# A change to a kernel

A Trainium2 kernel in Tile. Each change is traced through the code before it is run; then its result is given, and at the end why.

## The inputs

From the reference program:

~~~python
D_MODEL = 1024
BATCH = 1
SEQ = 512
DEPTH = 2
HEAD_DIM = 64
SWA_Q_HEADS = 8
SWA_KV_HEADS = 2
WINDOW = 128
BLOCK = 128
DIFF_HEADS = 4
DIFF_QK_DIM = 64
DIFF_V_DIM = 2 * DIFF_QK_DIM
D_FF = ((8 * D_MODEL // 3 + 127) // 128) * 128
CONV_WIDTH = 3
ROPE_THETA = 10000.0
EPS = 1e-6
NEG = -1e30
SWA_Q = SWA_Q_HEADS * HEAD_DIM
SWA_KV = SWA_KV_HEADS * HEAD_DIM
DIFF_Q = DIFF_HEADS * 2 * DIFF_QK_DIM
DIFF_V = DIFF_HEADS * DIFF_V_DIM
IN_COLS = SWA_Q + 2 * SWA_KV + 2 * DIFF_Q + DIFF_V
MIX_WIDTH = SWA_Q + DIFF_V
kernel_name = "hybrid_swa_sink_diffattn_convglu"
_drawn_inputs = setup_inputs
def setup_inputs(seed: int = 0) -> dict:
    key = jax.random.key(seed)
    ks = jax.random.split(key, 20)
    f32 = jnp.float32
    nrm = lambda k, shp, sc: jax.random.normal(k, shp, f32) * sc
    L = DEPTH
    return {
        "x": nrm(ks[0], (BATCH, SEQ, D_MODEL), 1.0),
        "g_attn": 1.0 + nrm(ks[1], (L, D_MODEL), 0.02),
        "w_in": nrm(ks[2], (L, D_MODEL, IN_COLS), D_MODEL ** -0.5),
        "qn_a": 1.0 + nrm(ks[3], (L, HEAD_DIM), 0.02),
        "kn_a": 1.0 + nrm(ks[4], (L, HEAD_DIM), 0.02),
        "sink": nrm(ks[5], (L, SWA_Q_HEADS), 0.5),
        "qn_b": 1.0 + nrm(ks[6], (L, DIFF_QK_DIM), 0.02),
        "kn_b": 1.0 + nrm(ks[7], (L, DIFF_QK_DIM), 0.02),
        "lq1": nrm(ks[8], (L, DIFF_QK_DIM), 0.1),
        "lk1": nrm(ks[9], (L, DIFF_QK_DIM), 0.1),
        "lq2": nrm(ks[10], (L, DIFF_QK_DIM), 0.1),
        "lk2": nrm(ks[11], (L, DIFF_QK_DIM), 0.1),
        "subln": 1.0 + nrm(ks[12], (L, DIFF_V_DIM), 0.02),
        "w_out": nrm(ks[13], (L, MIX_WIDTH, D_MODEL), MIX_WIDTH ** -0.5),
        "g_ffn": 1.0 + nrm(ks[14], (L, D_MODEL), 0.02),
        "w_up": nrm(ks[15], (L, D_MODEL, 2 * D_FF), D_MODEL ** -0.5),
        "conv_w": nrm(ks[16], (L, CONV_WIDTH, D_FF), CONV_WIDTH ** -0.5),
        "conv_b": nrm(ks[17], (L, D_FF), 0.02),
        "w_down": nrm(ks[18], (L, D_FF, D_MODEL), D_FF ** -0.5),
    }
def setup_inputs(seed=0):
    import zlib
    import numpy as np
    out = dict(_drawn_inputs(seed))
    spreads = {}
    factors = {'qn_a': 8.0,
     'kn_a': 8.0,
     'sink': 8.0,
     'qn_b': 4.513,
     'kn_b': 4.176,
     'lq1': 4.022,
     'lk2': 3.483,
     'subln': 4.042,
     'g_ffn': 3.007,
     'conv_b': 4.45}
    for name, (base, spread) in spreads.items():
        noise = np.random.default_rng([zlib.crc32(name.encode()), seed]).standard_normal(out[name].shape)
        drawn = base * np.exp(spread * noise) if base else spread * noise
        out[name] = __import__('jax').numpy.asarray(drawn.astype(out[name].dtype))
    for name, factor in factors.items():
        out[name] = (out[name] * factor).astype(out[name].dtype)
    return out
~~~

## The kernel

This version passes the check below. Parts that the changes do not touch are left out, as marked.

~~~python
import math
from contextlib import ExitStack
import numpy as np
import concourse.bass as bass
import concourse.tile as tile
from concourse import mybir
from concourse._compat import with_exitstack
F32 = mybir.dt.float32
F32R = mybir.dt.float32r
AF = mybir.ActivationFunctionType
ALU = mybir.AluOpType
AX = mybir.AxisListType.X
P = 128
S = 512
D = 1024
NK = D // P
NT = S // P
DEPTH = 2
HD = 64
D_FF = 2816
NF = D_FF // P
EPS = 1e-6
NEG = -1e30
FF_PARTS = ((0, 12), (12, 22))
CHUNKS = ("akv", "aq0", "aq1", "bv0", "bq0", "bk0", "bv1", "bq1", "bk1")
CW = 256
ATT = 92.0
AHEAD = 3
LAG = 2
RP = 7
YP = 3
SMP = 12
EARLY_IN = 4
FIRST_SQ = 4
N_COL = NK + NK + 3 * NF + NF + 1
N_ROW = 4 * HD + 8 + 4 * HD
# ... lines 37 to 53 left out
):
    nc = tc.nc
    PSUM = bass.MemoryType.PSUM
    const = ctx.enter_context(tc.tile_pool(name="const", bufs=1))
    sb = ctx.enter_context(tc.tile_pool(name="sb", bufs=1))
    ps = ctx.enter_context(tc.tile_pool(name="ps", bufs=1, space=PSUM))
    def pair(name):
        return sb.tile([P, 2, S], F32R, tag="pair", bufs=8, name=name)
    def keep(name):
        return sb.tile([P, 2, S], F32R, tag="keep", bufs=10, name=name)
    def hid(name, part):
        return sb.tile([P, S], F32R, tag=f"hid{part}", bufs=NK, name=name)
    def prob(name):
        return sb.tile([P, S], F32R, tag="prob", bufs=6, name=name)
    def tmp(name, n=S):
        return sb.tile([P, n], F32, tag="tmp", bufs=7, name=name)
    def rp(name):
        return sb.tile([P, CW], F32, tag="rp", bufs=RP, name=name)
    def yp(name):
        return sb.tile([P, CW], F32, tag="yp", bufs=YP, name=name)
    def small(name, n):
        return sb.tile([P, n], F32, tag="small", bufs=28, name=name)
    def smp(name, n):
        return sb.tile([P, n], F32, tag="smp", bufs=SMP, name=name)
    def mm(name):
        return ps.tile([P, S], F32, tag="mm", bufs=2, name=name)
    def at(name):
        return ps.tile([P, S], F32, tag="at", bufs=4, name=name)
    def accum(name):
        return ps.tile([P, S], F32, tag="acc", bufs=1, name=name)
    def tq(name):
        return ps.tile([P, S], F32, tag="tq", bufs=1, name=name)
    cyc = {"i": 0}
    def wide(name):
        cyc["i"] += 1
        return (mm, at, at)[cyc["i"] % 3](name)
    def run(gen):
        for _ in gen:
            pass
    def chain(*gens):
        for g in gens:
            yield from g
    def weave(*tracks):
        live = [[g, total, 0.0, None] for g, total in tracks]
        while live:
            free = [v for v in live if v[3] is None or v[3]()]
            tr = min(free, key=lambda v: v[2] / v[1])
            try:
                step = next(tr[0])
                tr[3] = step if callable(step) else None
                if tr[3] is None:
                    tr[2] += step
            except StopIteration:
                live.remove(tr)
    x_sb = [const.tile([P, S], F32, name=f"x{k}") for k in range(NK)]
    x_v = xT.rearrange("(k p) s -> p k s", p=P)
    out_v = out.rearrange("(k p) s -> p k s", p=P)
    ident = const.tile([P, P], F32, name="ident")
    cols = const.tile([P, DEPTH, N_COL], F32, name="cols")
    rope_sb = const.tile([P, 2, NT, HD], F32, name="rope_sb")
    mask_sb = const.tile([P, 3 * P], F32, name="mask_sb")
    ones = const.tile([P, 1], F32, name="ones")
    nhalf = const.tile([P, 1], F32, name="nhalf")
# ... lines 117 to 132 left out
        for pi, (f0, f1) in enumerate(FF_PARTS):
# ... lines 134 to 141 left out
    def emit_unit():
        i = state["emitted"]
        src, (k, n), kind = units[i]
        raw = sb.tile([P, k, n], F32, tag="wr", bufs=2, name=f"wr{i}")
        hi = sb.tile([P, k, n], F32R, tag="wh", bufs=3, name=f"wh{i}")
        lo = sb.tile([P, k, n], F32R, tag="wl", bufs=3, name=f"wl{i}")
# ... lines 148 to 154 left out
    def next_unit():
        while state["emitted"] < min(len(units), state["used"] + 1 + AHEAD):
            emit_unit()
        u = ready[state["used"]]
        state["used"] += 1
        return u
    def mm3(acc, a, b, start, stop):
        nc.tensor.matmul(acc, lhsT=a[0], rhs=b[0], start=start, stop=False)
        nc.tensor.matmul(acc, lhsT=a[0], rhs=b[1], start=False, stop=False)
        nc.tensor.matmul(acc, lhsT=a[1], rhs=b[0], start=False, stop=stop)
    class Norm:
        def __init__(self, l, base, name):
            self.l, self.base, self.name = l, base, name
            self.first = l == 0 and base == 0
            self.x = []
            self.hi = [None] * NK
            self.lo = [None] * NK
            self.part = [sb.tile([P, S], F32, tag="sum", bufs=1, name=f"{name}_sum")]
        def add(self, k, x):
            g = cols[:, self.l, self.base + k:self.base + k + 1]
            self.hi[k] = hid(f"{self.name}_h{k}", 0)
            self.lo[k] = hid(f"{self.name}_l{k}", 1)
            nc.scalar.activation(self.hi[k], x, AF.Copy, scale=g)
            nc.vector.scalar_tensor_tensor(out=self.lo[k], in0=x, scalar=g, in1=self.hi[k],
                                           op0=ALU.mult, op1=ALU.subtract)
            self.x.append(x)
        def square(self, k):
            if self.first and k == FIRST_SQ:
                self.part.append(tmp(f"{self.name}_sum2"))
            sq = self.part[-1] if k == 0 or self.first and k == FIRST_SQ else tmp(f"{self.name}_q{k}")
            if self.first and k < FIRST_SQ:
                nc.gpsimd.tensor_tensor(out=sq, in0=self.x[k], in1=self.x[k], op=ALU.mult)
            else:
                nc.scalar.activation(sq, self.x[k], AF.Square)
            if sq is not self.part[-1]:
                eng = nc.vector if self.first and k >= FIRST_SQ else nc.gpsimd
                eng.tensor_tensor(out=self.part[-1], in0=self.part[-1], in1=sq, op=ALU.add)
# ... lines 192 to 203 left out
    def rsqrt(o, i):
        nc.gpsimd.tensor_tensor(out=o, in0=i, in1=nhalf.broadcast_to([P, i.shape[1]]), op=ALU.pow)
    def split_out(hi, lo, src):
        nc.scalar.copy(hi, src)
        nc.vector.tensor_tensor(out=lo, in0=src, in1=hi, op=ALU.subtract)
    warm = const.tile([P, 1], F32, name="warm")
    nc.scalar.activation(warm, ones, AF.Copy, scale=ones)
# ... lines 211 to 225 left out
    for l in range(depth):
        lam_init = 0.8 - 0.6 * math.exp(-0.3 * l)
        rows = sb.tile([P, N_ROW], F32, tag="rows", bufs=1, name=f"rows{l}")
        nc.sync.dma_start(rows, row_par[l:l + 1, :].partition_broadcast(P))
        tabs = [None] * 4
        def make_tabs(which):
            for i in which:
                tabs[i] = sb.tile([P, 2, NT, HD], F32, tag=f"tab{i}", bufs=1, name=f"tab{l}_{i}")
# ... lines 234 to 244 left out
        sink = rows[:, 256:264]
        nsink = sb.tile([P, 8], F32, tag="nsink", bufs=2, name=f"nsink{l}")
# ... lines 247 to 255 left out
        nlam = sb.tile([P, 1], F32, tag="nlam", bufs=2, name=f"nlam{l}")
# ... lines 257 to 261 left out
        h_in = norm
        def project(name, done, alloc):
            w = [next_unit(), next_unit()]
            for t in range(NT):
                bank = alloc(f"pj{l}_{name}_{t}")
                for k in range(NK):
                    mm3(bank[:, :CW],
                        (h_in.hi[k][:, t * P:(t + 1) * P], h_in.lo[k][:, t * P:(t + 1) * P]),
                        (w[k // 4][0][:, k % 4, :], w[k // 4][1][:, k % 4, :]), k == 0, k == NK - 1)
                    if k % 4 == 3:
                        if k == NK - 1:
                            done(bank, t)
                        yield 1.3
        def qk_out(bank, t, n, tab, dst, nm, rq):
            nh = n // HD
            nm = f"{nm}{l}_{t}"
            if n == P:
                raw = bank
            else:
                raw = rp(f"raw_{nm}")
                nc.scalar.activation(raw, bank[:, :n], AF.Copy, scale=r_tok[:, t:t + 1])
            sq = rp(f"sq_{nm}")[:, :n]
            nc.scalar.activation(sq, raw, AF.Square)
            ss = smp(f"ss_{nm}", nh)
            nc.vector.tensor_reduce(out=ss, in_=sq.rearrange("p (h d) -> p h d", d=HD), axis=AX, op=ALU.add)
            sv = smp(f"sv_{nm}", nh)
            rv = raw.rearrange("p (h d) -> p h d", d=HD)
            if rq is None:
                nc.vector.tensor_scalar(out=sv, in0=ss, scalar1=1.0 / HD, scalar2=EPS, op0=ALU.mult, op1=ALU.add)
                rs = smp(f"rs_{nm}", nh)
                rsqrt(rs, sv)
                nc.vector.tensor_tensor(out=rv, in0=rv, in1=rs.unsqueeze(2).broadcast_to([P, nh, HD]), op=ALU.mult)
            else:
                nc.vector.tensor_scalar(out=sv, in0=ss, scalar1=EPS * HD, scalar2=None, op0=ALU.add)
                rsqrt(rq, sv)
            tb = sq
            sv_ = tab[:, 1, t].rearrange("p (two d) -> p two d", two=2).unsqueeze(1).broadcast_to([P, nh, 2, 32])
            (nc.vector if nm[1] == "a" else nc.gpsimd).tensor_tensor(out=tb.rearrange("p (h two d) -> p h two d", two=2, d=32),
                                    in0=raw.rearrange("p (h two d) -> p h two d", two=2, d=32)[:, :, ::-1, :],
                                    in1=sv_, op=ALU.mult)
            cv = tab[:, 0, t].unsqueeze(1).broadcast_to([P, nh, HD])
            nc.gpsimd.tensor_tensor(out=rv, in0=rv, in1=cv, op=ALU.mult)
            nc.gpsimd.tensor_tensor(out=raw, in0=raw, in1=tb, op=ALU.add)
            tr = tq(f"tr_{nm}")
            nb = n // P
            for b in range(nb):
                nc.tensor.transpose(tr[:, b * P:(b + 1) * P], raw[:, b * P:(b + 1) * P], ident)
            split_out(dst[0][:, :, t * P:(t + 1) * P] if nb > 1 else dst[0][:, t * P:(t + 1) * P],
                      dst[1][:, :, t * P:(t + 1) * P] if nb > 1 else dst[1][:, t * P:(t + 1) * P],
                      tr[:, :n].rearrange("p (b q) -> p b q", q=P) if nb > 1 else tr[:, :n])
        def v_out(src, hi, lo, t):
            nc.scalar.activation(hi, src, AF.Copy, scale=r_tok[:, t:t + 1])
            nc.vector.scalar_tensor_tensor(out=lo, in0=src, scalar=r_tok[:, t:t + 1], in1=hi,
                                           op0=ALU.mult, op1=ALU.subtract)
        ka_t, va_t = keep(f"ka{l}"), keep(f"va{l}")
        ka = (ka_t[:, 0], ka_t[:, 1])
        va = (va_t[:, 0], va_t[:, 1])
        def akv_done(bank, t):
            raw = rp(f"raw_kv{l}_{t}")
            nc.scalar.activation(raw, bank[:, :CW], AF.Copy, scale=r_tok[:, t:t + 1])
            split_out(va[0][:, t * P:(t + 1) * P], va[1][:, t * P:(t + 1) * P], raw[:, P:])
            qk_out(raw[:, :P], t, P, tabs[1], ka, "ka", None)
        run(project("akv", akv_done, at))
        rqa = sb.tile([P, NT, 4, 2], F32, tag="rqa", bufs=1, name=f"rqa{l}")
        rqb = sb.tile([P, NT, 4, 2], F32, tag="rqb", bufs=1, name=f"rqb{l}")
        qa = [(pair(f"qah{l}_{i}"), pair(f"qal{l}_{i}")) for i in range(2)]
        def proj_a(i, alloc):
            yield from project(f"aq{i}", lambda bank, t: qk_out(
                bank, t, CW, tabs[0], qa[i], f"qa{i}", rqa[:, t, 2 * i:2 * i + 2, :].rearrange("p a b -> p (a b)")), alloc)
        qk = {}
        banks = iter((mm, mm, at, at, at, at, mm, mm))
        run(proj_a(0, lambda name: next(banks)(name)))
        run(proj_a(1, lambda name: next(banks)(name)))
        y_hi = [None] * 8
        y_lo = [None] * 8
        ya = [(keep(f"yh{l}_{i}"), keep(f"yl{l}_{i}")) for i in range(2)]
        for i in range(4):
            y_hi[i], y_lo[i] = ya[i // 2][0][:, i % 2], ya[i // 2][1][:, i % 2]
        def a_scores(ip, qb):
            kb0, kb1 = max(qb - 1, 0), min(qb + 2, NT)
            n = (kb1 - kb0) * P
            m0 = (kb0 - qb + 1) * P
            nm = f"a{l}_{ip}_{qb}"
            q, k = qa[ip], ka
            mx = small(f"mx_{nm}", 4)
            so = []
            for i in range(2):
                sc = [at(f"sc_{nm}_{i}_{g}") for g in range(2)]
                for j, (u, v) in enumerate(((0, 0), (0, 1), (1, 0))):
                    for g in range(2):
                        rs = slice(g * HD, (g + 1) * HD)
                        nc.tensor.matmul(sc[g][:, :n], lhsT=q[u][rs, i, qb * P:(qb + 1) * P],
                                         rhs=k[v][rs, kb0 * P:kb1 * P], start=j == 0, stop=j == 2)
                for g in range(2):
                    s = tmp(f"so_{nm}_{i}_{g}")
                    nc.vector.tensor_tensor_reduce(out=s[:, :n], in0=sc[g][:, :n], in1=mask_sb[:, m0:m0 + n],
                                                   op0=ALU.add, op1=ALU.max, scale=1.0, scalar=-3.0e38,
                                                   accum_out=mx[:, 2 * i + g:2 * i + g + 1])
                    so.append(s)
                yield 1.0
            by_g = lambda v: v.rearrange("p (g i) -> p i g", g=2)[:, 2 * ip:2 * ip + 2, :]
            pairs = lambda v: v.rearrange("p (i g) -> p i g", g=2)
            rq = rqa[:, qb, 2 * ip:2 * ip + 2, :]
            ngm = small(f"ng_{nm}", 4)
            nc.vector.tensor_tensor(out=pairs(mx), in0=pairs(mx), in1=rq, op=ALU.mult)
            nc.vector.scalar_tensor_tensor(out=pairs(ngm), in0=pairs(mx), scalar=-1.0, in1=by_g(nsink),
                                           op0=ALU.mult, op1=ALU.min)
            dn = small(f"dn_{nm}", 4)
            nc.vector.tensor_tensor(out=pairs(dn), in0=pairs(ngm), in1=by_g(sink), op=ALU.add)
            es = small(f"es_{nm}", 4)
            nc.scalar.activation(es, dn, AF.Exp)
            ls = small(f"ls_{nm}", 4)
            for i in range(4):
                nc.scalar.activation(so[i][:, :n], so[i][:, :n], AF.Exp, bias=ngm[:, i:i + 1],
                                     scale=rqa[:, qb, 2 * ip + i // 2, i % 2:i % 2 + 1],
                                     accum_out=ls[:, i:i + 1])
            nc.vector.tensor_tensor(out=ls, in0=ls, in1=es, op=ALU.add)
            rl = small(f"rl_{nm}", 4)
            nc.vector.reciprocal(rl, ls)
            for i in range(4):
                nc.vector.tensor_scalar(out=so[i][:, :n], in0=so[i][:, :n], scalar1=rl[:, i:i + 1], scalar2=None,
                                        op0=ALU.mult)
            a_so[ip, qb] = so
        def a_values(ip, qb):
            kb0, kb1 = max(qb - 1, 0), min(qb + 2, NT)
            nkb = kb1 - kb0
            nm = f"a{l}_{ip}_{qb}"
            so = a_so.pop((ip, qb))
            pv = accum(f"pv_{nm}")
            pb = []
            for b in range(nkb):
                tr = at(f"pt_{nm}_{b}")
                for g in range(2):
                    for i in range(2):
                        o = (2 * g + i) * P
                        nc.tensor.transpose(tr[:, o:o + P], so[2 * i + g][:, b * P:(b + 1) * P], ident)
                ph = prob(f"ph_{nm}_{b}")
                pl = prob(f"pl_{nm}_{b}")
                split_out(ph, pl, tr)
                pb.append((ph, pl))
                yield 0.5
            for b in range(nkb):
                kb = kb0 + b
                mm3(pv, (va[0][:, kb * P:(kb + 1) * P], va[1][:, kb * P:(kb + 1) * P]), pb[b],
                    b == 0, b == nkb - 1)
                yield 0.65
            for g in range(2):
                rs = slice(g * HD, (g + 1) * HD)
                o = slice(qb * P, (qb + 1) * P)
                split_out(ya[ip][0][rs, :, o], ya[ip][1][rs, :, o],
                          pv[rs, g * 2 * P:(g + 1) * 2 * P].rearrange("p (a q) -> p a q", q=P))
        a_so = {}
        vb = {}
        def bv_done(half, bank, t):
            if t % 2 == 0:
                v = keep(f"vb{l}_{half}_{t}")
                vb[half, t // 2] = (v[:, 0], v[:, 1])
            o = slice(t % 2 * CW, t % 2 * CW + CW)
            v_out(bank[:, :CW], vb[half, t // 2][0][:, o], vb[half, t // 2][1][:, o], t)
        b_st = {}
        def b_scores(half, qb, j):
            h = 2 * half + j
            if j == 0:
                b_st[half, qb] = small(f"bl{l}_{half}_{qb}", 4)
            lsum = b_st[half, qb]
            nm = f"b{l}_{h}_{qb}"
            mx = small(f"mx_{nm}", 2)
            rq = rqb[:, qb, h, :]
            q, k = qk[half]
            e = []
            sc = [at(f"sc_{nm}_{c}") for c in range(2)]
            for i, (u, v) in enumerate(((0, 0), (0, 1), (1, 0))):
                for c in range(2):
                    rs = slice(c * HD, (c + 1) * HD)
                    nc.tensor.matmul(sc[c], lhsT=q[u][rs, j, qb * P:(qb + 1) * P], rhs=k[v][rs, j, :],
                                     start=i == 0, stop=i == 2)
            for c in range(2):
                nc.vector.tensor_reduce(out=mx[:, c:c + 1], in_=sc[c], axis=AX, op=ALU.max)
            nc.vector.scalar_tensor_tensor(out=mx, in0=mx, scalar=-1.0, in1=rq, op0=ALU.mult, op1=ALU.mult)
            for c in range(2):
                e.append(tmp(f"e_{nm}_{c}"))
                nc.scalar.activation(e[c], sc[c], AF.Exp, bias=mx[:, c:c + 1], scale=rq[:, c:c + 1],
                                     accum_out=lsum[:, 2 * j + c:2 * j + c + 1])
                yield 0.65
            rl = small(f"rl_{nm}", 1)
            nc.vector.reciprocal(rl, lsum[:, 2 * j + 1:2 * j + 2])
            al = small(f"al_{nm}", 1)
            nc.vector.tensor_scalar(out=al, in0=lsum[:, 2 * j:2 * j + 1], scalar1=rl, scalar2=nlam,
                                    op0=ALU.mult, op1=ALU.mult)
            nc.vector.scalar_tensor_tensor(out=e[0], in0=e[1], scalar=al, in1=e[0], op0=ALU.mult, op1=ALU.add)
            b_st[half, qb, j] = e[0]
        def b_values(half, qb, j):
# ... lines 454 to 459 left out
            tr = (mm if half and j else at)(f"wt_{nm}")
            for b in range(NT):
                nc.tensor.transpose(tr[:, b * P:(b + 1) * P], w[:, b * P:(b + 1) * P], ident)
            wh, wl = prob(f"wth_{nm}"), prob(f"wtl_{nm}")
            split_out(wh, wl, tr)
            yield 0.5
            for first in (True, False):
                for b in range(NT):
                    vh, vl = (v[:, b % 2 * CW + j * P:b % 2 * CW + j * P + P] for v in vb[half, b // 2])
                    o = slice(b * P, (b + 1) * P)
                    if first:
                        nc.tensor.matmul(yb[:, j * P:(j + 1) * P], lhsT=wh[:, o], rhs=vh, start=b == 0, stop=False)
                        nc.tensor.matmul(yb[:, j * P:(j + 1) * P], lhsT=wh[:, o], rhs=vl, start=False, stop=False)
                    else:
                        nc.tensor.matmul(yb[:, j * P:(j + 1) * P], lhsT=wl[:, o], rhs=vh, start=False, stop=b == NT - 1)
            yield 1.3
        def b_norm(half, qb):
            nm = f"yb{l}_{half}_{qb}"
            yb = b_st.pop((half, qb, "acc"))[:, :2 * P]
            lsum = b_st.pop((half, qb)).rearrange("p (t c) -> p t c", c=2)[:, :, 0]
            le = small(f"le_{nm}", 2)
            nc.vector.scalar_tensor_tensor(out=le, in0=lsum, scalar=EPS / (1.0 - lam_init) ** 2, in1=lsum,
                                           op0=ALU.mult, op1=ALU.mult)
            y = yp(f"y_{nm}")
            nc.scalar.copy(y, yb)
            sq = yp(f"sq_{nm}")
            nc.scalar.activation(sq, y, AF.Square)
            ss = small(f"ss_{nm}", 2)
            nc.vector.tensor_reduce(out=ss, in_=sq.rearrange("p (t d) -> p t d", d=P), axis=AX, op=ALU.add)
            g2 = (1.0 - lam_init) ** 2
            nc.vector.scalar_tensor_tensor(out=ss, in0=ss, scalar=1.0 / (P * g2), in1=le, op0=ALU.mult, op1=ALU.add)
            rr = small(f"rr_{nm}", 2)
            rsqrt(rr, ss)
            yv = y.rearrange("p (t d) -> p t d", d=P)
            nc.vector.tensor_tensor(out=yv, in0=yv, in1=rr.unsqueeze(2).broadcast_to([P, 2, P]), op=ALU.mult)
            yield 0.1
            tr = tq(f"tr_{nm}")
            for j in range(2):
                nc.tensor.transpose(tr[:, j * P:(j + 1) * P], y[:, j * P:(j + 1) * P], ident)
            if qb == 0:
                yh, yl = keep(f"yh{l}_b{half}"), keep(f"yl{l}_b{half}")
                b_st[half, "y"] = (yh, yl)
                for j in range(2):
                    y_hi[4 + 2 * half + j], y_lo[4 + 2 * half + j] = yh[:, j], yl[:, j]
            yh, yl = (v[:, :, qb * P:(qb + 1) * P] for v in b_st[half, "y"])
            trv = tr[:, :2 * P].rearrange("p (a q) -> p a q", q=P)
            sg = cols[:, l, c3:c3 + 1]
            nc.scalar.activation(yh, trv, AF.Copy, scale=sg)
            nc.vector.scalar_tensor_tensor(out=yl, in0=trv, scalar=sg, in1=yh, op0=ALU.mult, op1=ALU.subtract)
            b_st["yb", half, qb] = True
            yield 0.25
        def attend():
            seq = [("a", qb, ip) for ip in range(2) for qb in range(NT)]
            seq += [(half, qb, j) for half in range(2) for qb in range(NT) for j in range(2)]
            waiting, norms = [], []
            def values():
                kind, qb, j = waiting.pop(0)
                if kind == "a":
                    yield from a_values(j, qb)
                    if (qb, j) == (NT - 1, 1):
                        b_st["ya"] = True
                else:
                    yield from b_values(kind, qb, j)
                    while norms:
                        yield from norms.pop(0)
                    if j == 1:
                        norms.append(b_norm(kind, qb))
                        yield next(norms[0])
            for kind, qb, j in seq:
                if kind == "a":
                    yield from a_scores(j, qb)
                else:
                    if (qb, j) == (0, 0):
                        yield lambda: ("done", kind) in qk
                    yield from b_scores(kind, qb, j)
                waiting.append((kind, qb, j))
                while len(waiting) > (1 if kind == "a" else LAG):
                    yield from values()
            while waiting:
                yield from values()
            while norms:
                yield from norms.pop(0)
        def proj_b(half):
            qk[half] = ((pair(f"bqh{l}_{half}"), pair(f"bql{l}_{half}")), (pair(f"bkh{l}_{half}"), pair(f"bkl{l}_{half}")))
            yield from project(f"bv{half}", lambda bank, t: bv_done(half, bank, t), mm)
            yield from project(f"bq{half}", lambda bank, t: qk_out(
                bank, t, CW, tabs[2], qk[half][0], f"bq{half}",
                rqb[:, t, 2 * half:2 * half + 2, :].rearrange("p a b -> p (a b)")), mm)
            yield from project(f"bk{half}", lambda bank, t: qk_out(
                bank, t, CW, tabs[3], qk[half][1], f"bk{half}", None), mm)
            qk["done", half] = True
        norm = Norm(l, c0, f"nf{l}")
        def out_pass(p, alloc):
            k0, nk = ((0, 4), (4, 2))[p]
            yield lambda: ("ya" if p == 0 else ("yb", 0, NT - 1)) in b_st
            for d in range(NK):
                if d * nk % 8 == 0:
                    w = next_unit()
                acc = alloc(f"wo{l}_{p}_{d}")
                for k in range(nk):
                    kk = d * nk % 8 + k
                    mm3(acc, (w[0][:, kk, :], w[1][:, kk, :]), (y_hi[k0 + k], y_lo[k0 + k]), k == 0, k == nk - 1)
                    if k % 2:
                        yield 1.3
                nc.vector.tensor_tensor(out=x_sb[d], in0=x_sb[d], in1=acc, op=ALU.add)
        def out_last(half, w, alloc):
            yield lambda: ("yb", 1, 2 * half + 1) in b_st
            o = slice(half * CW, (half + 1) * CW)
            for d in range(NK):
                acc = alloc(f"wo{l}_2_{half}_{d}")[:, :CW]
                wh, wl = w[d // 4]
                for i, (a, y) in enumerate(((wh, y_hi), (wl, y_hi), (wh, y_lo))):
                    for k in range(2):
                        nc.tensor.matmul(acc, lhsT=a[:, 2 * d % 8 + k, :], rhs=y[6 + k][:, o],
                                         start=i + k == 0, stop=i + k == 3)
                nc.vector.tensor_tensor(out=x_sb[d][:, o], in0=x_sb[d][:, o], in1=acc, op=ALU.add)
                yield 0.65
                if half:
                    norm.add(d, x_sb[d])
                    if d > 1:
                        norm.square(d - 2)
        w_last = []
        def out_tail():
            yield lambda: ("yb", 1, 1) in b_st
            w_last.extend([next_unit(), next_unit()])
            yield from out_last(0, w_last, mm)
        weave((attend(), ATT),
              (chain(proj_b(0), proj_b(1), out_pass(0, mm), out_pass(1, mm), out_tail()), 98.6))
        run(out_last(1, w_last, wide))
        norm.square(NK - 2)
        norm.square(NK - 1)
# ... lines 591 to 600 left out
        for pi, (f0, f1) in enumerate(FF_PARTS):
            act = []
            for f in range(f0, f1):
# ... lines 604 to 617 left out
                nc.vector.scalar_tensor_tensor(out=cv, in0=g[:, 0:S], scalar=cw[0], in1=cv, op0=ALU.mult, op1=ALU.add)
                nc.vector.scalar_tensor_tensor(out=cv, in0=g[:, 2:S + 2], scalar=cw[2], in1=cv, op0=ALU.mult, op1=ALU.add)
                nc.scalar.activation(cv, cv, AF.Silu)
                nc.gpsimd.tensor_tensor(out=cv, in0=cv, in1=rb, op=ALU.mult)
                nc.vector.tensor_tensor(out=cv, in0=cv, in1=acc[1], op=ALU.mult)
                a = (pair if f % 2 else keep)(f"act{l}_{f}")
                split_out(a[:, 0], a[:, 1], cv)
                act.append((a[:, 0], a[:, 1]))
            last = pi == len(FF_PARTS) - 1
            for d in range(NK):
# ... lines 628 to 645 left out
def _lay_out(inp):
    a = {k: np.asarray(v) for k, v in inp.items()}
    L = DEPTH
# ... lines 649 to 652 left out
    qb0, kb0, vb0 = 768, 1280, 1792
# ... lines 654 to 668 left out
    for i, (f0, f1) in enumerate(FF_PARTS):
# ... lines 670 to 681 left out
    tab = np.stack([np.concatenate([c, c], 1), np.concatenate([-s, s], 1)]).astype(np.float32)
    tab = np.ascontiguousarray(tab.reshape(2, NT, P, HD).transpose(2, 0, 1, 3))
# ... lines 684 to 689 left out
def _build(nc, arrays, depth=DEPTH):
    ap = {n: nc.dram_tensor(n, v.shape, F32, kind="ExternalInput").ap() for n, v in arrays.items()}
    out = nc.dram_tensor("outT", (D, S), F32, kind="ExternalOutput").ap()
    with tile.TileContext(nc, schedule_with_timeline_sim=True) as tc:
        kernel_body(
            tc, ap["xT"], ap["w_in"], ap["w_out0"], ap["w_out1"], ap["w_up"],
            tuple(ap[f"w_down{i}"] for i in range(len(FF_PARTS))), ap["col_par"], ap["row_par"],
            ap["rope"], ap["mask"], ap["ident"], out, depth)
def kernel(**inputs):
    import concourse.bacc as bacc
    from concourse.bass_utils import run_bass_kernel_spmd
    arrays = {**_lay_out(inputs), **_shape_constants()}
    nc = bacc.Bacc("TRN2", target_bir_lowering=False, num_devices=1)
    _build(nc, arrays)
    r = run_bass_kernel_spmd(nc, [arrays], core_ids=[0])
    return np.ascontiguousarray(r.results[0]["outT"].T)[None]
~~~

## The check

Each version is built for the chip and then run in the instruction-level simulator with its race detector on. The run must end, and the outputs must be finite and agree with the reference within bounds. A version can fail by a data race, a semaphore race, a deadlock, NaN or inf, wrong values, a read of memory that it has not written, or a refusal by the build. The simulator fills memory that was never written with NaN and refuses most reads of bytes that still belong to an earlier tile. Tile gives a tile its slot at its first write; tiles of one tag take their slots in the order in which the code first writes them, while other ready work may be reordered; a deadlock over slots is found when the kernel is built.

## Change 1, to the kernel above

~~~diff
--- before.py
+++ after.py
@@ -24,10 +24,11 @@
 FF_PARTS = ((0, 12), (12, 22))
 CHUNKS = ("akv", "aq0", "aq1", "bv0", "bq0", "bk0", "bv1", "bq1", "bk1")
 CW = 256
-ATT = 92.0
+ATT = 73.0
+REST = 107.0
 AHEAD = 3
 LAG = 2
-RP = 7
+RP = 4
 YP = 3
 SMP = 12
 EARLY_IN = 4
@@ -57,16 +58,20 @@
     const = ctx.enter_context(tc.tile_pool(name="const", bufs=1))
     sb = ctx.enter_context(tc.tile_pool(name="sb", bufs=1))
     ps = ctx.enter_context(tc.tile_pool(name="ps", bufs=1, space=PSUM))
-    def pair(name):
-        return sb.tile([P, 2, S], F32R, tag="pair", bufs=8, name=name)
-    def keep(name):
-        return sb.tile([P, 2, S], F32R, tag="keep", bufs=10, name=name)
+    def blk(name, dtype=F32R):
+        return sb.tile([P, 2, S], dtype, tag="blk", bufs=10, name=name)
+    def kset(name):
+        return sb.tile([P, 4, S], F32R, tag="kk", bufs=4, name=name)
+    def rd(name):
+        return sb.tile([P, 2 * CW], F32, tag="rd", bufs=2, name=name)
+    def qd(name):
+        return sb.tile([P, S], F32R, tag="qd", bufs=3, name=name)
     def hid(name, part):
         return sb.tile([P, S], F32R, tag=f"hid{part}", bufs=NK, name=name)
     def prob(name):
-        return sb.tile([P, S], F32R, tag="prob", bufs=6, name=name)
+        return sb.tile([P, S], F32R, tag="prob", bufs=4, name=name)
     def tmp(name, n=S):
-        return sb.tile([P, n], F32, tag="tmp", bufs=7, name=name)
+        return sb.tile([P, n], F32, tag="tmp", bufs=6, name=name)
     def rp(name):
         return sb.tile([P, CW], F32, tag="rp", bufs=RP, name=name)
     def yp(name):
@@ -272,13 +277,11 @@
                         if k == NK - 1:
                             done(bank, t)
                         yield 1.3
-        def qk_out(bank, t, n, tab, dst, nm, rq):
+        def normed(bank, t, raw, tab, nm, rq, twice=None):
+            n = raw.shape[1]
             nh = n // HD
             nm = f"{nm}{l}_{t}"
-            if n == P:
-                raw = bank
-            else:
-                raw = rp(f"raw_{nm}")
+            if bank is not None:
                 nc.scalar.activation(raw, bank[:, :n], AF.Copy, scale=r_tok[:, t:t + 1])
             sq = rp(f"sq_{nm}")[:, :n]
             nc.scalar.activation(sq, raw, AF.Square)
@@ -301,140 +304,162 @@
                                     in1=sv_, op=ALU.mult)
             cv = tab[:, 0, t].unsqueeze(1).broadcast_to([P, nh, HD])
             nc.gpsimd.tensor_tensor(out=rv, in0=rv, in1=cv, op=ALU.mult)
-            nc.gpsimd.tensor_tensor(out=raw, in0=raw, in1=tb, op=ALU.add)
+            if twice is None:
+                nc.gpsimd.tensor_tensor(out=raw, in0=raw, in1=tb, op=ALU.add)
+            else:
+                both = lambda v: v.rearrange("p (h d) -> p h d", d=HD).unsqueeze(2).broadcast_to([P, nh, 2, HD])
+                nc.gpsimd.tensor_tensor(out=twice.rearrange("p (h u d) -> p h u d", u=2, d=HD), in0=both(raw),
+                                        in1=both(tb), op=ALU.add)
+        def k_twice(bank, t, raw, tab, nm, hi, lo):
+            nh = raw.shape[1] // HD
+            tw = rd(f"tw_{nm}{l}_{t}")[:, :nh * P]
+            normed(bank, t, raw, tab, nm, None, tw)
+            tr = tq(f"tr_{nm}{l}_{t}")
+            for h in range(nh):
+                nc.tensor.transpose(tr[:, h * P:(h + 1) * P], tw[:, h * P:(h + 1) * P], ident)
+            split_out(hi[:, :, t * P:(t + 1) * P], lo[:, :, t * P:(t + 1) * P],
+                      tr[:, :nh * P].rearrange("p (h q) -> p h q", q=P))
+        def q_stack(pairs, nm):
             tr = tq(f"tr_{nm}")
-            nb = n // P
-            for b in range(nb):
-                nc.tensor.transpose(tr[:, b * P:(b + 1) * P], raw[:, b * P:(b + 1) * P], ident)
-            split_out(dst[0][:, :, t * P:(t + 1) * P] if nb > 1 else dst[0][:, t * P:(t + 1) * P],
-                      dst[1][:, :, t * P:(t + 1) * P] if nb > 1 else dst[1][:, t * P:(t + 1) * P],
-                      tr[:, :n].rearrange("p (b q) -> p b q", q=P) if nb > 1 else tr[:, :n])
+            for i, q in enumerate(pairs):
+                nc.tensor.transpose(tr[:, i * P:(i + 1) * P], q, ident)
+            trv = tr[:, :2 * P].rearrange("p (i q) -> p i q", q=P)
+            st = qd(f"q_{nm}").rearrange("p (i c q) -> p i c q", c=2, q=P)
+            for c in range(2):
+                a, o = slice(c * HD, (c + 1) * HD), slice((1 - c) * HD, (2 - c) * HD)
+                nc.scalar.copy(st[a, :, c], trv[a])
+                nc.vector.tensor_tensor(out=st[o, :, c], in0=trv[a], in1=st[a, :, c], op=ALU.subtract)
+            return st
         def v_out(src, hi, lo, t):
             nc.scalar.activation(hi, src, AF.Copy, scale=r_tok[:, t:t + 1])
             nc.vector.scalar_tensor_tensor(out=lo, in0=src, scalar=r_tok[:, t:t + 1], in1=hi,
                                            op0=ALU.mult, op1=ALU.subtract)
-        ka_t, va_t = keep(f"ka{l}"), keep(f"va{l}")
-        ka = (ka_t[:, 0], ka_t[:, 1])
-        va = (va_t[:, 0], va_t[:, 1])
+        ka = kset(f"ka{l}")
+        va = blk(f"va{l}").rearrange("p a s -> p (a s)").rearrange("p (t x e) -> p t x e", t=NT, e=HD)
         def akv_done(bank, t):
             raw = rp(f"raw_kv{l}_{t}")
             nc.scalar.activation(raw, bank[:, :CW], AF.Copy, scale=r_tok[:, t:t + 1])
-            split_out(va[0][:, t * P:(t + 1) * P], va[1][:, t * P:(t + 1) * P], raw[:, P:])
-            qk_out(raw[:, :P], t, P, tabs[1], ka, "ka", None)
+            split_out(va[:, t, 0:4:3, :], va[:, t, 1:3, :], raw[:, P:].rearrange("p (g e) -> p g e", e=HD))
+            k_twice(None, t, raw[:, :P], tabs[1], "ka", ka[:, 0:2], ka[:, 2:4])
         run(project("akv", akv_done, at))
         rqa = sb.tile([P, NT, 4, 2], F32, tag="rqa", bufs=1, name=f"rqa{l}")
         rqb = sb.tile([P, NT, 4, 2], F32, tag="rqb", bufs=1, name=f"rqb{l}")
-        qa = [(pair(f"qah{l}_{i}"), pair(f"qal{l}_{i}")) for i in range(2)]
+        def q_tile(name):
+            return blk(name, F32).rearrange("p a s -> p (a s)").rearrange("p (t c) -> p t c", t=NT)
+        qa = [q_tile(f"qa{l}_{i}") for i in range(2)]
         def proj_a(i, alloc):
-            yield from project(f"aq{i}", lambda bank, t: qk_out(
-                bank, t, CW, tabs[0], qa[i], f"qa{i}", rqa[:, t, 2 * i:2 * i + 2, :].rearrange("p a b -> p (a b)")), alloc)
+            yield from project(f"aq{i}", lambda bank, t: normed(
+                bank, t, qa[i][:, t], tabs[0], f"qa{i}",
+                rqa[:, t, 2 * i:2 * i + 2, :].rearrange("p a b -> p (a b)")), alloc)
         qk = {}
         banks = iter((mm, mm, at, at, at, at, mm, mm))
         run(proj_a(0, lambda name: next(banks)(name)))
         run(proj_a(1, lambda name: next(banks)(name)))
         y_hi = [None] * 8
         y_lo = [None] * 8
-        ya = [(keep(f"yh{l}_{i}"), keep(f"yl{l}_{i}")) for i in range(2)]
+        ya = [(blk(f"yh{l}_{i}"), blk(f"yl{l}_{i}")) for i in range(2)]
         for i in range(4):
             y_hi[i], y_lo[i] = ya[i // 2][0][:, i % 2], ya[i // 2][1][:, i % 2]
-        def a_scores(ip, qb):
+        def a_scores(g, qb):
             kb0, kb1 = max(qb - 1, 0), min(qb + 2, NT)
             n = (kb1 - kb0) * P
             m0 = (kb0 - qb + 1) * P
-            nm = f"a{l}_{ip}_{qb}"
-            q, k = qa[ip], ka
+            nm = f"a{l}_{g}_{qb}"
+            if g == 0:
+                a_q[qb] = [q_stack([qa[i][:, qb, :P], qa[i][:, qb, P:]], f"{nm}_{i}") for i in range(2)]
+                yield 0.45
             mx = small(f"mx_{nm}", 4)
             so = []
-            for i in range(2):
-                sc = [at(f"sc_{nm}_{i}_{g}") for g in range(2)]
-                for j, (u, v) in enumerate(((0, 0), (0, 1), (1, 0))):
-                    for g in range(2):
-                        rs = slice(g * HD, (g + 1) * HD)
-                        nc.tensor.matmul(sc[g][:, :n], lhsT=q[u][rs, i, qb * P:(qb + 1) * P],
-                                         rhs=k[v][rs, kb0 * P:kb1 * P], start=j == 0, stop=j == 2)
-                for g in range(2):
-                    s = tmp(f"so_{nm}_{i}_{g}")
-                    nc.vector.tensor_tensor_reduce(out=s[:, :n], in0=sc[g][:, :n], in1=mask_sb[:, m0:m0 + n],
-                                                   op0=ALU.add, op1=ALU.max, scale=1.0, scalar=-3.0e38,
-                                                   accum_out=mx[:, 2 * i + g:2 * i + g + 1])
-                    so.append(s)
-                yield 1.0
-            by_g = lambda v: v.rearrange("p (g i) -> p i g", g=2)[:, 2 * ip:2 * ip + 2, :]
-            pairs = lambda v: v.rearrange("p (i g) -> p i g", g=2)
-            rq = rqa[:, qb, 2 * ip:2 * ip + 2, :]
+            for i in range(4):
+                sc = at(f"sc_{nm}_{i}")
+                for u in range(2):
+                    nc.tensor.matmul(sc[:, :n], lhsT=a_q[qb][i // 2][:, i % 2, g], rhs=ka[:, 2 * u + g, kb0 * P:kb1 * P],
+                                     start=u == 0, stop=u == 1)
+                s = tmp(f"so_{nm}_{i}")
+                nc.vector.tensor_tensor_reduce(out=s[:, :n], in0=sc[:, :n], in1=mask_sb[:, m0:m0 + n],
+                                               op0=ALU.add, op1=ALU.max, scale=1.0, scalar=-3.0e38,
+                                               accum_out=mx[:, i:i + 1])
+                so.append(s)
+                yield 0.3
+            rq = rqa[:, qb, :, g]
             ngm = small(f"ng_{nm}", 4)
-            nc.vector.tensor_tensor(out=pairs(mx), in0=pairs(mx), in1=rq, op=ALU.mult)
-            nc.vector.scalar_tensor_tensor(out=pairs(ngm), in0=pairs(mx), scalar=-1.0, in1=by_g(nsink),
+            nc.vector.tensor_tensor(out=mx, in0=mx, in1=rq, op=ALU.mult)
+            nc.vector.scalar_tensor_tensor(out=ngm, in0=mx, scalar=-1.0, in1=nsink[:, 4 * g:4 * g + 4],
                                            op0=ALU.mult, op1=ALU.min)
             dn = small(f"dn_{nm}", 4)
-            nc.vector.tensor_tensor(out=pairs(dn), in0=pairs(ngm), in1=by_g(sink), op=ALU.add)
+            nc.vector.tensor_tensor(out=dn, in0=ngm, in1=sink[:, 4 * g:4 * g + 4], op=ALU.add)
             es = small(f"es_{nm}", 4)
             nc.scalar.activation(es, dn, AF.Exp)
             ls = small(f"ls_{nm}", 4)
             for i in range(4):
                 nc.scalar.activation(so[i][:, :n], so[i][:, :n], AF.Exp, bias=ngm[:, i:i + 1],
-                                     scale=rqa[:, qb, 2 * ip + i // 2, i % 2:i % 2 + 1],
-                                     accum_out=ls[:, i:i + 1])
+                                     scale=rqa[:, qb, i, g:g + 1], accum_out=ls[:, i:i + 1])
             nc.vector.tensor_tensor(out=ls, in0=ls, in1=es, op=ALU.add)
             rl = small(f"rl_{nm}", 4)
             nc.vector.reciprocal(rl, ls)
             for i in range(4):
                 nc.vector.tensor_scalar(out=so[i][:, :n], in0=so[i][:, :n], scalar1=rl[:, i:i + 1], scalar2=None,
                                         op0=ALU.mult)
-            a_so[ip, qb] = so
-        def a_values(ip, qb):
+            a_so[g, qb] = so
+        def a_values(g, qb):
             kb0, kb1 = max(qb - 1, 0), min(qb + 2, NT)
             nkb = kb1 - kb0
-            nm = f"a{l}_{ip}_{qb}"
-            so = a_so.pop((ip, qb))
+            nm = f"a{l}_{g}_{qb}"
+            so = a_so.pop((g, qb))
             pv = accum(f"pv_{nm}")
             pb = []
+            def product(b):
+                v = va[:, kb0 + b, 2 * g:2 * g + 2, :].rearrange("p x e -> p (x e)")
+                for u in range(2):
+                    nc.tensor.matmul(pv, lhsT=v, rhs=pb[b][u], start=b + u == 0, stop=b + u == nkb)
             for b in range(nkb):
                 tr = at(f"pt_{nm}_{b}")
-                for g in range(2):
-                    for i in range(2):
-                        o = (2 * g + i) * P
-                        nc.tensor.transpose(tr[:, o:o + P], so[2 * i + g][:, b * P:(b + 1) * P], ident)
+                for i in range(4):
+                    nc.tensor.transpose(tr[:, i * P:(i + 1) * P], so[i][:, b * P:(b + 1) * P], ident)
                 ph = prob(f"ph_{nm}_{b}")
                 pl = prob(f"pl_{nm}_{b}")
                 split_out(ph, pl, tr)
                 pb.append((ph, pl))
-                yield 0.5
-            for b in range(nkb):
-                kb = kb0 + b
-                mm3(pv, (va[0][:, kb * P:(kb + 1) * P], va[1][:, kb * P:(kb + 1) * P]), pb[b],
-                    b == 0, b == nkb - 1)
-                yield 0.65
-            for g in range(2):
-                rs = slice(g * HD, (g + 1) * HD)
+                yield 0.45
+                if b:
+                    product(b - 1)
+                    yield 0.46
+            product(nkb - 1)
+            yield 0.46
+            rs, ro = slice(g * HD, (g + 1) * HD), slice((1 - g) * HD, (2 - g) * HD)
+            y = rd(f"y_{nm}")
+            nc.scalar.copy(y[rs, :S], pv[ro])
+            nc.vector.tensor_tensor(out=y[rs, :S], in0=pv[rs], in1=y[rs, :S], op=ALU.add)
+            for ip in range(2):
                 o = slice(qb * P, (qb + 1) * P)
                 split_out(ya[ip][0][rs, :, o], ya[ip][1][rs, :, o],
-                          pv[rs, g * 2 * P:(g + 1) * 2 * P].rearrange("p (a q) -> p a q", q=P))
-        a_so = {}
+                          y[rs, 2 * ip * P:(2 * ip + 2) * P].rearrange("p (a q) -> p a q", q=P))
+        a_so, a_q = {}, {}
         vb = {}
         def bv_done(half, bank, t):
             if t % 2 == 0:
-                v = keep(f"vb{l}_{half}_{t}")
-                vb[half, t // 2] = (v[:, 0], v[:, 1])
-            o = slice(t % 2 * CW, t % 2 * CW + CW)
-            v_out(bank[:, :CW], vb[half, t // 2][0][:, o], vb[half, t // 2][1][:, o], t)
+                vb[half, t // 2] = blk(f"vb{l}_{half}_{t}").rearrange("p a s -> p (a s)").rearrange(
+                    "p (t j u e) -> p t j u e", t=2, j=2, u=2)
+            v = vb[half, t // 2][:, t % 2]
+            v_out(bank[:, :CW].rearrange("p (j e) -> p j e", j=2), v[:, :, 0, :], v[:, :, 1, :], t)
         b_st = {}
         def b_scores(half, qb, j):
             h = 2 * half + j
+            q, k = qk[half]
             if j == 0:
                 b_st[half, qb] = small(f"bl{l}_{half}_{qb}", 4)
+                b_st[half, qb, "q"] = q_stack([q[:, qb, :P], q[:, qb, P:]], f"b{l}_{half}_{qb}")
+                yield 0.22
             lsum = b_st[half, qb]
             nm = f"b{l}_{h}_{qb}"
             mx = small(f"mx_{nm}", 2)
             rq = rqb[:, qb, h, :]
-            q, k = qk[half]
             e = []
             sc = [at(f"sc_{nm}_{c}") for c in range(2)]
-            for i, (u, v) in enumerate(((0, 0), (0, 1), (1, 0))):
-                for c in range(2):
-                    rs = slice(c * HD, (c + 1) * HD)
-                    nc.tensor.matmul(sc[c], lhsT=q[u][rs, j, qb * P:(qb + 1) * P], rhs=k[v][rs, j, :],
-                                     start=i == 0, stop=i == 2)
+            for c in range(2):
+                for u in range(2):
+                    nc.tensor.matmul(sc[c], lhsT=b_st[half, qb, "q"][:, j, c], rhs=k[u][:, 2 * j + c, :],
+                                     start=u == 0, stop=u == 1)
             for c in range(2):
                 nc.vector.tensor_reduce(out=mx[:, c:c + 1], in_=sc[c], axis=AX, op=ALU.max)
             nc.vector.scalar_tensor_tensor(out=mx, in0=mx, scalar=-1.0, in1=rq, op0=ALU.mult, op1=ALU.mult)
@@ -442,7 +467,7 @@
                 e.append(tmp(f"e_{nm}_{c}"))
                 nc.scalar.activation(e[c], sc[c], AF.Exp, bias=mx[:, c:c + 1], scale=rq[:, c:c + 1],
                                      accum_out=lsum[:, 2 * j + c:2 * j + c + 1])
-                yield 0.65
+                yield 0.46
             rl = small(f"rl_{nm}", 1)
             nc.vector.reciprocal(rl, lsum[:, 2 * j + 1:2 * j + 2])
             al = small(f"al_{nm}", 1)
@@ -462,26 +487,24 @@
                 nc.tensor.transpose(tr[:, b * P:(b + 1) * P], w[:, b * P:(b + 1) * P], ident)
             wh, wl = prob(f"wth_{nm}"), prob(f"wtl_{nm}")
             split_out(wh, wl, tr)
-            yield 0.5
-            for first in (True, False):
+            yield 0.45
+            for w, u in ((wh, 2), (wl, 1)):
                 for b in range(NT):
-                    vh, vl = (v[:, b % 2 * CW + j * P:b % 2 * CW + j * P + P] for v in vb[half, b // 2])
-                    o = slice(b * P, (b + 1) * P)
-                    if first:
-                        nc.tensor.matmul(yb[:, j * P:(j + 1) * P], lhsT=wh[:, o], rhs=vh, start=b == 0, stop=False)
-                        nc.tensor.matmul(yb[:, j * P:(j + 1) * P], lhsT=wh[:, o], rhs=vl, start=False, stop=False)
-                    else:
-                        nc.tensor.matmul(yb[:, j * P:(j + 1) * P], lhsT=wl[:, o], rhs=vh, start=False, stop=b == NT - 1)
-            yield 1.3
+                    v = vb[half, b // 2][:, b % 2, j, :u, :].rearrange("p u e -> p (u e)")
+                    nc.tensor.matmul(yb[:, 2 * j * P:(2 * j + u) * P], lhsT=w[:, b * P:(b + 1) * P], rhs=v,
+                                     start=u == 2 and b == 0, stop=u == 1 and b == NT - 1)
+            yield 0.92
         def b_norm(half, qb):
             nm = f"yb{l}_{half}_{qb}"
-            yb = b_st.pop((half, qb, "acc"))[:, :2 * P]
+            yb = b_st.pop((half, qb, "acc")).rearrange("p (j u e) -> p j u e", j=2, u=2)
             lsum = b_st.pop((half, qb)).rearrange("p (t c) -> p t c", c=2)[:, :, 0]
             le = small(f"le_{nm}", 2)
             nc.vector.scalar_tensor_tensor(out=le, in0=lsum, scalar=EPS / (1.0 - lam_init) ** 2, in1=lsum,
                                            op0=ALU.mult, op1=ALU.mult)
             y = yp(f"y_{nm}")
-            nc.scalar.copy(y, yb)
+            yv = y.rearrange("p (t d) -> p t d", d=P)
+            nc.scalar.copy(yv, yb[:, :, 0, :])
+            nc.vector.tensor_tensor(out=yv, in0=yb[:, :, 1, :], in1=yv, op=ALU.add)
             sq = yp(f"sq_{nm}")
             nc.scalar.activation(sq, y, AF.Square)
             ss = small(f"ss_{nm}", 2)
@@ -490,14 +513,13 @@
             nc.vector.scalar_tensor_tensor(out=ss, in0=ss, scalar=1.0 / (P * g2), in1=le, op0=ALU.mult, op1=ALU.add)
             rr = small(f"rr_{nm}", 2)
             rsqrt(rr, ss)
-            yv = y.rearrange("p (t d) -> p t d", d=P)
             nc.vector.tensor_tensor(out=yv, in0=yv, in1=rr.unsqueeze(2).broadcast_to([P, 2, P]), op=ALU.mult)
             yield 0.1
             tr = tq(f"tr_{nm}")
             for j in range(2):
                 nc.tensor.transpose(tr[:, j * P:(j + 1) * P], y[:, j * P:(j + 1) * P], ident)
             if qb == 0:
-                yh, yl = keep(f"yh{l}_b{half}"), keep(f"yl{l}_b{half}")
+                yh, yl = blk(f"yh{l}_b{half}"), blk(f"yl{l}_b{half}")
                 b_st[half, "y"] = (yh, yl)
                 for j in range(2):
                     y_hi[4 + 2 * half + j], y_lo[4 + 2 * half + j] = yh[:, j], yl[:, j]
@@ -509,7 +531,7 @@
             b_st["yb", half, qb] = True
             yield 0.25
         def attend():
-            seq = [("a", qb, ip) for ip in range(2) for qb in range(NT)]
+            seq = [("a", qb, g) for qb in range(NT) for g in range(2)]
             seq += [(half, qb, j) for half in range(2) for qb in range(NT) for j in range(2)]
             waiting, norms = [], []
             def values():
@@ -540,13 +562,13 @@
             while norms:
                 yield from norms.pop(0)
         def proj_b(half):
-            qk[half] = ((pair(f"bqh{l}_{half}"), pair(f"bql{l}_{half}")), (pair(f"bkh{l}_{half}"), pair(f"bkl{l}_{half}")))
+            qk[half] = (q_tile(f"bq{l}_{half}"), (kset(f"bkh{l}_{half}"), kset(f"bkl{l}_{half}")))
             yield from project(f"bv{half}", lambda bank, t: bv_done(half, bank, t), mm)
-            yield from project(f"bq{half}", lambda bank, t: qk_out(
-                bank, t, CW, tabs[2], qk[half][0], f"bq{half}",
+            yield from project(f"bq{half}", lambda bank, t: normed(
+                bank, t, qk[half][0][:, t], tabs[2], f"bq{half}",
                 rqb[:, t, 2 * half:2 * half + 2, :].rearrange("p a b -> p (a b)")), mm)
-            yield from project(f"bk{half}", lambda bank, t: qk_out(
-                bank, t, CW, tabs[3], qk[half][1], f"bk{half}", None), mm)
+            yield from project(f"bk{half}", lambda bank, t: k_twice(
+                bank, t, rp(f"raw_bk{half}{l}_{t}"), tabs[3], f"bk{half}", *qk[half][1]), mm)
             qk["done", half] = True
         norm = Norm(l, c0, f"nf{l}")
         def out_pass(p, alloc):
@@ -584,7 +606,7 @@
             w_last.extend([next_unit(), next_unit()])
             yield from out_last(0, w_last, mm)
         weave((attend(), ATT),
-              (chain(proj_b(0), proj_b(1), out_pass(0, mm), out_pass(1, mm), out_tail()), 98.6))
+              (chain(proj_b(0), proj_b(1), out_pass(0, mm), out_pass(1, mm), out_tail()), REST))
         run(out_last(1, w_last, wide))
         norm.square(NK - 2)
         norm.square(NK - 1)
@@ -620,7 +642,13 @@
                 nc.scalar.activation(cv, cv, AF.Silu)
                 nc.gpsimd.tensor_tensor(out=cv, in0=cv, in1=rb, op=ALU.mult)
                 nc.vector.tensor_tensor(out=cv, in0=cv, in1=acc[1], op=ALU.mult)
-                a = (pair if f % 2 else keep)(f"act{l}_{f}")
+                if f - f0 < 10:
+                    a = blk(f"act{l}_{f}")
+                elif f - f0 == 10:
+                    last_act = kset(f"act{l}_{f}")
+                    a = last_act[:, 0:2]
+                else:
+                    a = last_act[:, 2:4]
                 split_out(a[:, 0], a[:, 1], cv)
                 act.append((a[:, 0], a[:, 1]))
             last = pi == len(FF_PARTS) - 1
~~~

### Trace

1. Hunks in order.
 - Constants: `ATT` 73, `REST` 107, `RP` 4.
 - Pools: `pair`/`keep` become `blk` (10 slots of 4 KiB), `kset` (4 of 8 KiB), `rd` (2 of 2 KiB) and `qd` (3 of 2 KiB). `prob` goes to 4 and `tmp` to 6.
 - `qk_out` becomes `normed`, `k_twice` and `q_stack`. `va`, `ka` and `qa` get new layouts.
 - `a_scores`/`a_values` go per g with four i; `pv` products are interleaved.
 - `bv_done`, `b_scores`, `b_values` and `b_norm` take stacked operands.
 - `seq` goes qb-outer. `proj_b` uses `q_tile` and `kset`. The weave total is `REST`. FFN acts use `blk` plus one `kset`.

2. Values of q·k. `q_stack` writes hi of component c on partitions `a` and lo on `o`, so `st[:, i, c]` fills all 128 rows. `k_twice` repeats each 64-wide k head (`broadcast_to([P, nh, 2, HD])`), so the transpose has k on both row halves. The product with `ka[:, 2 * u + g]` for u=0,1 is (qhi+qlo)·(khi+klo). The hi set is `ka[:, 0:2]` and the lo set is `ka[:, 2:4]`; the indices agree. For b, `k[u][:, 2 * j + c, :]` matches head 2j+c, and four heads fill tr's 512 columns.

3. Values of p·v. `va[:, t, 0:4:3, :]` is x=0,3 (hi), and 1:3 is lo. For g=0, x=0,1 is hi,lo; for g=1, x=2,3 is lo,hi. `pv[rs]` is therefore the hi part and `pv[ro]` the lo part in both cases. The stop test `b + u == nkb` holds only for b=nkb-1, u=1, and start only for b=u=0. Columns i=2ip+i' feed `ya[ip][..][rs, :, o]`. `rqa[:, qb, :, g]` and `sink[:, 4 * g:4 * g + 4]` equal the old index maps.

4. b values. In (t j u e), e=128. wh writes 256 columns (vh|vl), wl adds onto the first 128. Does the start for j=1 clear the bits of j=0? It clears the whole bank, as the Trainium skill's PSUM page says, but the j=0 group has ended before j=1 is issued, and matmuls complete in order. Data stays. `b_norm` adds u=0 and u=1. The line that forms `yb` is left out; the use with columns to 512 needs the full bank.

5. Operand legality. `nc.vector.tensor_tensor(out=st[o, :, c], in0=trv[a], in1=st[a, :, c]` has one PSUM input and one SBUF input. `y[rs]` add: also one PSUM input. `split_out` from `y[rs]` has two SBUF inputs starting in one quadrant. GpSimd's `twice` add touches SBUF only. PSUM reads stay within one bank. The operands fit.

6. First reads. `ya` gets rows g=0 and g=1 in separate writes before "ya" is set at (3,1). `rd` rows outside rs are never read. `last_act` is written at f-f0=10 and used at 11; part 1 has ten acts, all `blk`. Each read has a writer.

7. `tmp` with 6 slots. Scores n+1 need four tiles while four of item n live, so so2 and so3 wait for values n, later in code. Can values n run? `at` holds sc2, sc3, leaving two banks for tr0, tr1. tr2 follows `split_out` of tr0. `prob` holds two pairs, and the third waits for `product(0)`, which needs only `acc`. It runs. At the a/b boundary: 4 so + one e[0] + two e = 7 against 6. The last e waits for a_values(1,3), which has three `at` banks. No cycle.

8. `qd`: two tiles per qb with three slots. The next one waits for scores g=1 of the previous qb, earlier in code, whose matmuls do not need `tmp`. Fine.

9. `blk` order. va, qa0, qa1, vb0_0, ya×4, vb0_2, bq0 make ten. vb1_0 is written near rest 32.5, attend 22.2. The last `q_stack` of qa is at attend 8.55+11.83=20.4, so both qa are free. bq1 comes at rest 42.9 (attend 29.3), while va is read until attend 31.7. Does a_values(1,3) depend on bq1? It uses `at`, `prob`, `acc` and `rd`; bq1 holds only `mm` and waits. It proceeds.

10. yh_b0, yl_b0 come at attend 39.07, rest 57.3. Live then: ya×4, vb×4, bq0, bq1, ten in all. tr_yb0_0 holds the single `tq` meanwhile, so q_stack(0,3) and bk1 t=2,3 stop, and vb0 and bq0 cannot be freed. Only ya can be freed, by `out_pass(0)` up to d=7. Its `mm` banks follow bk1 t=3, whose bank is freed by the copy to raw: `rp` has four slots for raw2, sq2, raw3, sq3, and `rd` two for tw2, tw3. It therefore gets its banks without `tq`.

11. Does a half-1 `wt` tile, also `mm`, stand before d=7? d=7 starts at rest 62.4+18.2=80.6, fraction 0.753. wt of (1,0,1) starts at attend 29.6+8.24+4.12+10.96+1.37+1.4=55.69, fraction 0.763. d=7 is first, by about one step. The cycle wt → tq → yh_b0 → ya → d=7 → wt is thus not formed. Four ya slots then serve yb0 and yb1. This counts no yield in the left-out head of b_values.

12. `kset`: ka, bkh0, bkl0, bkh1 fill four. bkl1 at rest 53.3 needs ka, last read before attend 27.8. Fine. Gates: ("done",1) is at fraction 0.583 against 0.642, and ("yb",0,3) is near 0.76 against 0.778. One track is always free.

13. Space. Old: 32+40+12+14+7=105 KiB. New: 40+32+4+6+8+12+4=106 KiB. In bytes: 108544 new tags, const 21440, hid 32768, weights 32768 (4 KiB units assumed), sum 2048, yp 3072, rows 2080, tabs 8192, small tags 1664; total 212576 against about 212,800. Left-out tiles (the widened g) must fit in about 250 bytes. g with S+2 columns in `tmp` adds 192. The old sum left about 1,300. The exact total cannot be formed, and no printed line exceeds the limit.

14. Weighing. Arithmetic, operands and coverage agree. The riskiest access is the first write of yh_b0, closed by `acc = alloc(f"wo{l}_{p}_{d}")` for d=7 preceding wt in `mm`. Second is the narrow space sum. The forecast is a pass, with deadlock and space refusal as the residual risks.

Verdict before the run: it passes the check (chance of passing: 69 in 100).

### Result

The version passed the check. It also gave the right result on a Trainium2 chip.

## Why change 1 passed

A near version deadlocked:

~~~text
DeadlockException: Deadlock detected!
Tile tr_b0_0_2_2374 (needed by I-2375, InstMatmult from kernel.py::325) is waiting for a slot of tag 'tq' of pool 'ps' (bufs=1); all of that tag's slots are held by tr_bk10_0_2353.
Tile bkl0_1_1723 (needed by I-2359, InstTensorTensor from kernel.py::213) is waiting for a slot of tag 'kk' of pool 'sb' (bufs=3); all of that tag's slots are held by bkh0_0_759, bkh0_1_1722, bkl0_0_760.
Tile tw_bk10_3_2595 (needed by I-2608, InstTensorTensor from kernel.py::311) is waiting for a slot of tag 'rd' of pool 'sb' (bufs=2); all of that tag's slots are held by tw_bk10_1_2437, tw_bk10_2_2513.
[cut]
~~~

From that version to this one:

~~~diff
--- before.py
+++ after.py
@@ -62,15 +62,15 @@
         return sb.tile([P, 2, S], dtype, tag="blk", bufs=10, name=name)
     def kset(name):
-        return sb.tile([P, 4, S], F32R, tag="kk", bufs=3, name=name)
+        return sb.tile([P, 4, S], F32R, tag="kk", bufs=4, name=name)
     def rd(name):
         return sb.tile([P, 2 * CW], F32, tag="rd", bufs=2, name=name)
     def qd(name):
-        return sb.tile([P, S], F32R, tag="qd", bufs=4, name=name)
+        return sb.tile([P, S], F32R, tag="qd", bufs=3, name=name)
     def hid(name, part):
         return sb.tile([P, S], F32R, tag=f"hid{part}", bufs=NK, name=name)
     def prob(name):
-        return sb.tile([P, S], F32R, tag="prob", bufs=6, name=name)
+        return sb.tile([P, S], F32R, tag="prob", bufs=4, name=name)
     def tmp(name, n=S):
-        return sb.tile([P, n], F32, tag="tmp", bufs=7, name=name)
+        return sb.tile([P, n], F32, tag="tmp", bufs=6, name=name)
     def rp(name):
         return sb.tile([P, CW], F32, tag="rp", bufs=RP, name=name)
@@ -409,4 +409,8 @@
             pv = accum(f"pv_{nm}")
             pb = []
+            def product(b):
+                v = va[:, kb0 + b, 2 * g:2 * g + 2, :].rearrange("p x e -> p (x e)")
+                for u in range(2):
+                    nc.tensor.matmul(pv, lhsT=v, rhs=pb[b][u], start=b + u == 0, stop=b + u == nkb)
             for b in range(nkb):
                 tr = at(f"pt_{nm}_{b}")
@@ -418,10 +422,9 @@
                 pb.append((ph, pl))
                 yield 0.45
-            for b in range(nkb):
-                v = va[:, kb0 + b, 2 * g:2 * g + 2, :].rearrange("p x e -> p (x e)")
-                for p in pb[b]:
-                    nc.tensor.matmul(pv, lhsT=v, rhs=p, start=b == 0 and p is pb[b][0],
-                                     stop=b == nkb - 1 and p is pb[b][1])
-                yield 0.46
+                if b:
+                    product(b - 1)
+                    yield 0.46
+            product(nkb - 1)
+            yield 0.46
             rs, ro = slice(g * HD, (g + 1) * HD), slice((1 - g) * HD, (2 - g) * HD)
             y = rd(f"y_{nm}")
~~~

The rule, stated in the check, is that a tag's slots go out in order of first write. Half 1's first `k_twice` fills the only `tq` bank with `tr_bk10_0`. Its `split_out` then writes `kset` tiles `bkh0_1` and `bkl0_1`.

With three `kk` slots, `ka` had given way to `bkh0_1`. `bkl0_1` then waited on `bkh0_0` and `bkl0_0`; the message names these two and `bkh0_1` as the holders. The two are read until `b_scores` ends half 0. The `q_stack` for half 0, qb 2 (`tr_b0_0_2`) needs `tq`, so the cycle closes. `tw_bk10_3` waiting on `rd` is backlog behind that bank.

`tag="kk", bufs=4` breaks it: `ka`, `bkh0_0`, `bkl0_0` and `bkh0_1` hold four slots, and `bkl0_1` takes `ka`'s. The last score reads of `ka` precede it in code (attend before 27.8 of 73, about 0.38; first write of `bkl0_1` at rest 53.3 of 107, about 0.50), and none of them needs a half-1 tile. The 8 KiB slot is paid by one `qd` (2), two `prob` (4) and one `tmp` (2).

The trace in hindsight. The forecast was right. Step 12 decided it: `bkl1` needs only `ka`, already past its last score. It did not follow the link through `tq` that the near run exposed, although step 10 followed the same bank for `yh_b0`. Step 9 is false in one place: "vb0_0, ya×4, vb0_2". `vb0_2` is written at rest 6.5 of 107 (0.061), `ya` at attend 4.67 of 73 (0.064), so `vb0_2` comes first; the ten remain ten. The result settles the space doubt of step 13, which rested on assumed 4 KiB units and left-out tiles, and the `wt` order of step 11, whose `b_values` head is left out.

To carry over. When tiles of several phases are merged into one tag, list its holders at each first write, and check that the slot needed next is freed without the single PSUM bank that the waiting writer already holds.
